# A change to a kernel

A Trainium2 kernel in raw Bass. Each change is traced through the code before it is run; then its result is given, and at the end why.

## The inputs

From the reference program:

~~~python
D_MODEL = 1024
BATCH = 1
SEQ = 128
DEPTH = 2
DEC_BATCH = 1
DEC_SEQ = 256
PAST_LEN = 128
GRID_W = 64
ROPE_BASE = 10000.0
DIFF_HEADS = 4
DIFF_DH = 64
DIFF_WIDTH = DIFF_HEADS * 2 * DIFF_DH
POOL_GROUPS = 4
POOL_WIDTH = D_MODEL - DIFF_WIDTH
POOL_GC = POOL_WIDTH // POOL_GROUPS
POOL_WINDOWS = (2, 4, 8, 16)
Q_BLOCK = 128
W_IN_A = 3 * DIFF_WIDTH + POOL_WIDTH
MLSTM_HEADS = 8
MLSTM_DH = D_MODEL // MLSTM_HEADS
MLSTM_CHUNK = 64
N_GATES = 4
W_IN_C = 4 * D_MODEL + N_GATES * MLSTM_HEADS
D_FF = 2816
N_EXPERTS = 8
TOP_K = 2
D_FF_EXPERT = 1792
LN_EPS = 1e-5
kernel_name = "diffattn_pool_mlstm_moe_prefix_dit_step"
~~~

The reference program's inputs, by name, type and shape:

~~~text
x_prompt: float32 [1, 128, 1024]
x_sample: float32 [1, 256, 1024]
c: float32 [1, 1024]
cache_k: float32 [1, 1, 4, 128, 128]
cache_v: float32 [1, 1, 4, 128, 128]
state_C: float32 [1, 1, 2, 8, 128, 128]
state_n: float32 [1, 1, 2, 8, 128]
state_m: float32 [1, 1, 2, 8]
c_ctx: float32 [1024]
ada_w: float32 [2, 1024, 6144]
ada_b: float32 [2, 6144]
ln_g: float32 [2, 2, 1024]
ln_b: float32 [2, 2, 1024]
w_in_a: float32 [1, 1024, 2048]
diff_lambda: float32 [1, 4, 64]
diff_norm_g: float32 [1, 128]
pool_w: float32 [1, 4, 128, 128]
pool_scale: float32 [1, 512]
w_out_a: float32 [1, 1024, 1024]
ffn_w_gu: float32 [1, 1024, 5632]
ffn_w_down: float32 [1, 2816, 1024]
w_in_c: float32 [1, 1024, 4128]
b_gates_c: float32 [1, 32]
mlstm_norm_g: float32 [1, 1024]
w_out_c: float32 [1, 1024, 1024]
router_w: float32 [1, 1024, 8]
router_b: float32 [1, 8]
moe_w_gu: float32 [1, 8, 1024, 3584]
moe_w_down: float32 [1, 8, 1792, 1024]
~~~

## The kernel

This version passes the check below. Parts that the changes do not touch are left out, as marked.

~~~python
import math
from contextlib import ExitStack
import numpy as np
import concourse.bass as bass
from concourse import mybir
D = 1024
KT = D // 128
T = 384
TT = T // 128
HA = 4
HM = 8
FF = 2816
FC = FF // 128
NE = 8
FE = 1792
MC = FE // 256
NBMAX = 18
ALPHA = 4.0 ** 0.25
EPS = 1e-5
LAM_INIT = 0.8 - 0.6 * math.exp(0.0)
BIG_NEG = -1e30
FAR = 4096.0
# ... lines 23 to 25 left out
RING = 6
LOOK = 5
MRING = 14
# ... lines 29 to 43 left out
U_OUTC = U_ADA_LATE + KT * (LATE[1] - LATE[0])
U_MOE = U_OUTC + KT
# ... lines 46 to 52 left out
S_MOE = split_count(U_MOE - 1)
UB = 6 * MC
# ... lines 55 to 61 left out
def constants():
    p = np.arange(128)
    cols = {}
    cols["ident"] = np.eye(128)
    t = np.arange(256)
    axis, half, freq = (p // 32) % 2, (p // 16) % 2, p % 16
# ... lines 68 to 76 left out
    for half in range(2):
# ... lines 78 to 81 left out
    cols["iota8"] = np.tile(np.arange(8), (128, 1))
    cols["iota16"] = np.tile(np.arange(16), (128, 1))
    cols["iota_far"] = np.tile(np.arange(128) + FAR, (128, 1))
    cols["small"] = np.tile(np.array([EPS, 1.0, 0.0]), (128, 1))
# ... lines 86 to 90 left out
    def pool(n_tokens):
        m = np.zeros((4, n_tokens, n_tokens), np.float32)
        for g, w in enumerate(WINDOWS):
            for to in range(n_tokens):
                lo, hi = max(to - w // 2, 0), min(to + w // 2 - 1, n_tokens - 1)
# ... lines 96 to 108 left out
        self.eng, self.sem, self.base, self.n = eng, sem, 0, 0
    def step(self, ins):
        ins.then_inc(self.sem, 1)
        self.n += 1
        self.eng.wait_ge(self.sem, self.base + self.n)
def backbone_step(nc, a, out, scr):
# ... lines 115 to 117 left out
    with ctx:
        def sb(name, shape, dt=f32):
            return ctx.enter_context(nc.sbuf_tensor(name, shape, dt))
        def sem(name):
            return ctx.enter_context(nc.semaphore(name))
# ... lines 123 to 125 left out
        X = sb("X", [128, TT, D])
        Hh = sb("Hh", [128, KT, T], f32r)
        Hl = sb("Hl", [128, KT, T], f32r)
        gate_bc = sb("gate_bc", [128, 2, 2, D])
# ... lines 130 to 134 left out
        abias = sb("abias", [128, 512])
# ... lines 136 to 140 left out
        mv = sb("mv", [128, TT, 2])
        rstd = sb("rstd", [128, TT])
# ... lines 143 to 155 left out
        slot_u = sb("slot_u", [128, TT, 2], u32)
        wts = sb("wts", [128, TT, 2])
        idx_u = sb("idx_u", [128, TT, 8], u32)
        NBIG = 16600
        BIG = sb("BIG", [128, NBIG])
        def C(name, parts=128, lo=0, n=None):
            o, w = CAT[name]
            n = w - lo if n is None else n
            return cst[0:parts, o + lo:o + lo + n]
        top = [0]
        def area(shape, at=None):
            if at is not None:
                top[0] = at
            n = int(np.prod(shape[1:]))
            v = BIG[0:shape[0], top[0]:top[0] + n]
            top[0] += n
            assert top[0] <= NBIG, top[0]
            if len(shape) == 2:
                return v
            names = "abcd"[:len(shape) - 1]
            kw = {names[i]: shape[1 + i] for i in range(1, len(names))}
            return v.rearrange(f"p ({' '.join(names)}) -> p {' '.join(names)}", **kw)
        XRAW = [11860, 12884, 13908, 14932, 2048, 3072, 4096, 5120]
        lng = area([128, D], 9216)
        lnb = area([128, D])
# ... lines 181 to 239 left out
        asum = area([128, TT, NE])
        rk = area([128, TT, NE])
        bb = area([128, 12, NE])
        wk = area([128, 2, TT, NE])
        slf = area([128, TT, 2])
        e2 = area([128, TT, 2])
        eid = area([1, 16, 2 * NE])
        assert top[0] <= XRAW[0]
        zero = area([128, D], 11264)
        sel = area([128, TT, 128], 1024)
        acum = area([128, 4, NE], 15956)
        rkc = area([128, 4, NE])
        hsn = [area([128, D], 0), None]
        gp = area([128, 2, 2, 256])
        yb = [area([128, D], 6144), None]
# ... lines 255 to 261 stand in the diff
        lo_made = sem("lo_made")
        unit_used = sem("unit_used")
        tile_done = sem("tile_done")
        x_loaded = sem("x_loaded")
# ... lines 266 to 269 left out
        dve_step = sem("dve_step")
# ... lines 271 to 316 left out
        var_made = sem("var_made")
        rstd_made = sem("rstd_made")
        normed = sem("normed")
        x_done = sem("x_done")
# ... lines 321 to 323 left out
        x_out = sem("x_out")
# ... lines 325 to 367 left out
        def stream(sp, first, last):
            for n in range(first, last):
                if n >= RING:
                    if n - RING in IS_ADA:
                        sp.wait_ge(unit_used, n - RING + 1)
                    else:
                        sp.wait_ge(lo_made, split_count(n - RING))
                src = source(n)
# ... lines 376 to 378 left out
                sp.dma_start(dst, src).then_inc(raw_full[n % RING], 16)
        class Splits:
            def __init__(self, eng, upper):
                self.eng, self.upper, self.n = eng, upper, 0
            def upto(self, last):
                while self.n <= min(last, U_MOE - 1):
# ... lines 385 to 388 left out
                    if self.upper:
                        if n >= RING:
                            self.eng.wait_ge(unit_used, n - RING + 1)
                        self.eng.wait_ge(raw_full[s], 16 * (n // RING + 1))
                        self.eng.activation(whi[:, s, :], raw[:, s, :], ACT.Copy).then_inc(hi_made, 1)
                    else:
                        self.eng.wait_ge(hi_made, split_count(n))
                        self.eng.tensor_tensor(wlo[:, s, :], raw[:, s, :], whi[:, s, :].bitcast(f32),
                                               ALU.subtract).then_inc(lo_made, 1)
                    self.n += 1
        def t_product(pe, n, w):
# ... lines 400 to 403 left out
            pe.wait_ge(lo_made, split_count(n))
# ... lines 405 to 409 left out
            last.then_inc(unit_used, 1)
# ... lines 411 to 418 left out
        def n_product(pe, n, sh, sl, first, final):
            pe.wait_ge(lo_made, split_count(n))
            for t in range(TT):
                last = n_tile(pe, n, t, sh, sl, first, final)
            last.then_inc(unit_used, 1)
        def n_last(pe, st, items):
            for t in range(TT):
                for i, (n, sh, sl) in enumerate(items):
                    if t == 0:
                        pe.wait_ge(lo_made, split_count(n))
                    last = n_tile(pe, n, t, sh, sl, False, i == len(items) - 1)
                    if t == TT - 1:
                        last.then_inc(unit_used, 1)
# ... lines 432 to 453 left out
        def pe_ada_vectors(pe):
# ... lines 455 to 457 left out
            pe.transpose(PS[:, 4, 64:128], lnrow, C("ident", 64, 0, 64)).then_inc(cond_step, 1)
# ... lines 459 to 495 left out
        def pe_ada_unit(s, q, k, n):
# ... lines 497 to 513 left out
            last.then_inc(unit_used, 1)
# ... lines 515 to 538 left out
        def act_ada_after(s, q, k):
            for x in gate_parts(q, k):
                grp, half = x // 2, x % 2
                s.eng.wait_ge(gate_spread, 4 * sum(1 for y in GATES if y < q) + x + 1)
                s.eng.activation(gate_bc[:, (q % 6) // 3, grp, 512 * half:512 * half + 512], PS[:, s.spread_bank(q), :],
                                 ACT.Copy).then_inc(gate_made, 1)
# ... lines 545 to 606 left out
        def act_mod(act, st, t, halves):
            sub, grp = st % 2, (1 if t == 0 else 0)
            for half in halves:
                before_turn(act, st, t, half + 1)
                for i in range(4 * half, 4 * half + 4):
                    last = act.activation(H32[:, i, 128 * t:128 * t + 128],
                                          PS[:, 2 * t + half, 128 * (i % 4):128 * (i % 4) + 128],
                                          ACT.Identity, bias=modc[:, 2 * sub, i, grp:grp + 1],
                                          scale=modc[:, 2 * sub + 1, i, grp:grp + 1])
# ... lines 616 to 632 left out
        def act_upper(act, st, t, half=None):
# ... lines 634 to 642 left out
        def dve_lower(dve, st, t, made, half=None):
# ... lines 644 to 653 left out
        def dve_norm_sum(dve, ch, st, t, src):
            sub, grp = st % 2, (1 if t == 0 else 0)
            lt = ltmp[:, t % 2, :].rearrange("p (a n) -> p a n", a=2)
            dve.tensor_tensor(lt, src, gate_bc[:, sub, grp, :].rearrange("p (a n) -> p a n", a=2),
                              ALU.mult).then_inc(nat_read, 1)
            if st:
                dve.wait_ge(x_done, TT * (st - 1) + t + 1)
            dve.wait_ge(nat_read, TT * st + t + 1)
            ch.step(dve.scalar_tensor_tensor(X[:, t, :], X[:, t, :], ALPHA, ltmp[:, t % 2, :], ALU.mult, ALU.add))
            for half in range(2):
                last = dve.bn_stats(stats[:, t, half, :], X[:, t, 512 * half:512 * half + 512])
            ch.step(last)
            dve.bn_aggr(mv[:, t, :], stats[:, t, :, :].rearrange("p a b -> p (a b)")).then_inc(var_made, 1)
        def dve_norm_scale(dve, st, t):
            dve.wait_ge(rstd_made, TT * st + t + 1)
            dve.tensor_scalar(X[:, t, :], X[:, t, :], mv[:, t, 0:1], rstd[:, t:t + 1],
                              ALU.subtract, ALU.mult).then_inc(normed, 1)
        def dve_norm(dve, ch, st, last, parts=True):
            src = lambda t: PS[:, 2 * t:2 * t + 2, :]
# ... lines 673 to 686 left out
        def act_rstd(act, ch, st, t):
            act.wait_ge(var_made, TT * st + t + 1)
            ch.step(act.activation(rstd[:, t:t + 1], mv[:, t, 1:2], ACT.Ln, bias=C("small", 128, 0, 1)))
            act.activation(rstd[:, t:t + 1], rstd[:, t:t + 1], ACT.Exp, scale=-0.5).then_inc(rstd_made, 1)
        def act_norm(act, ch, st, parts=True):
# ... lines 692 to 719 left out
        def pool_norm(pool, ch, st):
            pool.wait_ge(ln_in, 32 * (st + 1))
            for t in range(TT if st < 3 else TT - 1):
                if st < 2:
                    pool.wait_ge(hl_made, TT * (st + 2))
                elif st == 3:
                    pool.wait_ge(normed, TT * st + t + 1)
                ch.step(pool.tensor_tensor(X[:, t, :], X[:, t, :], lng, ALU.mult))
                pool.tensor_tensor(X[:, t, :], X[:, t, :], lnb, ALU.add).then_inc(x_done, 1)
# ... lines 729 to 880 left out
        def act_attn_exp(act, u):
# ... lines 882 to 885 left out
            for j in range(2):
                act.activation(pr[:, r, j, 0:nk], PS[:, b + j, 0:nk], ACT.Exp,
                               bias=att[:, r, j:j + 1], accum_out=att[:, r, 4 + j:5 + j]).then_inc(ex_made, 1)
        def act_attn_rs(act, ch, u):
# ... lines 890 to 892 left out
            ch.step(act.activation(rr[:, u % 2, :], summed_at(u), ACT.Ln, scale=1.0 / 128,
                                   bias=C("small", 128, 0, 1)))
# ... lines 895 to 901 left out
        def act_mixer0(act, ch, sp_):
            ada = Ada(act, "act", sp_, MID)
            for i, (kind, m) in enumerate(INA_ORDER):
# ... lines 905 to 908 left out
                if kind == "t":
                    act.wait_ge(unit_used, U_INA_T + i + 1)
                    b, freed, _ = b67(W_INA + m)
                    act.activation((qT if m < 4 else kT)[:, m % 4, :], PS[:, b, 0:T], ACT.Copy,
                                   scale=(0.125 if m < 4 else 1.0)).then_inc(freed, 1)
# ... lines 914 to 1134 left out
        def pe_mixer1(pe):
# ... lines 1136 to 1146 left out
            rows = [(g[0], t) for t in range(TT)] + [(g[4], t) for t in range(TT)] + [(g[5], 0), (n0r, 0)]
# ... lines 1148 to 1219 left out
            n_tile(pe, U_OUTC, 2, Hh[:, 0, :], Hl[:, 0, :], True, False).then_inc(unit_used, 1)
# ... lines 1221 to 1230 left out
            pe.transpose(PS[0:16, 7, 0:128], nfin, C("ident")).then_inc(nf_turned, 1)
# ... lines 1232 to 1236 left out
        def act_rows_a(act, ch):
            act.wait_ge(gates_mm, 1)
            act.activation(g[0], PS[0:16, 4, 0:T], ACT.Identity, bias=bgi[:, 0:1]).then_inc(gi_made, 1)
        def act_rows_b(act, ch):
            act.wait_ge(nab_made, 1)
            ch.step(act.activation(g[2], g[2], ACT.Exp))
            act.activation(g[2], g[2], ACT.Ln, bias=C("small", 16, 1, 1)).then_inc(soft_made, 1)
        def act_rows_c(act, ch):
            act.wait_ge(rows_made, 1)
            act.activation(g[4], g[3], ACT.Exp, scale=-1.0).then_inc(rows_exp, 1)
            act.activation(wint, g[2][:, 128:T], ACT.Exp, scale=-1.0, bias=m0c[:, 0:1]).then_inc(rows_exp, 1)
            act.activation(g[5][:, 0:128], g[0][:, 0:128], ACT.Exp, bias=gm[:, 1:2]).then_inc(rows_exp, 1)
        def dve_rows(dve, ch, sp_):
# ... lines 1250 to 1269 left out
            def pick(dst):
# ... lines 1271 to 1284 left out
        def act_mixer1(act, ch, sp_):
            sp_.upto(U_INC_T + RING - 1)
            act_rows_a(act, ch)
            for m in range(24):
                act.wait_ge(unit_used, U_INC_T + m + 1)
# ... lines 1290 to 1293 left out
                else:
                    act.activation(dst, PS[:, b, 0:T], ACT.Copy, scale=(1.0, SCL)[m // 8]).then_inc(freed, 1)
# ... lines 1296 to 1301 left out
            act.wait_ge(unit_used, U_ADA_LATE)
            act.wait_ge(x_done, 2 * TT)
            for t in range(TT):
                act.activation(V1[:, t, 0:4, 0:128], PS[:, 2 * t, :].rearrange("p (h n) -> p h n", h=4),
                               ACT.Copy).then_inc(v1_act, 1)
# ... lines 1307 to 1309 left out
            for i in range(NM + 3):
                if i < NM:
# ... lines 1312 to 1315 left out
                    for key in range(3):
                        last = act.activation(key_blocks(E[:, i % 2, :], d, key),
                                              key_rows(neg_rows[:, T * i:T * i + T], d, key), ACT.Exp,
                                              bias=nat[:, key, r:r + 1])
                    last.then_inc(e_made, 1)
                if 0 <= i - 1 < NM:
# ... lines 1322 to 1327 left out
                    act.activation(nfin[:, r:r + 1], PS[:, 7, 128:129], ACT.Copy).then_inc(co_made, 1)
                if i < NM and i % 2 == 0:
# ... lines 1330 to 1333 left out
                    for d in range(2):
                        last = act.activation(kw[:, d, :], PS[:, 4, 0:128], ACT.Identity,
                                              scale=nat[:, 6, 8 * d + h:8 * d + h + 1], bias=C("small", 128, 2, 1))
                    last.then_inc(kw_made, 1)
                if i >= 2 and i % 2 == 0 and i // 2 <= HM:
# ... lines 1339 to 1341 left out
                    act.activation(hrs, hrs, ACT.Exp, scale=-0.5).then_inc(hrstd, 1)
                if i < NM:
                    ada.units(2)
                if i >= 3 and i % 2 == 1:
                    h = (i - 3) // 2
                    act.wait_ge(ht_made, h + 1)
                    act.activation(Hh[:, h, :], ht[:, :], ACT.Copy).then_inc(mh_hi, 1)
# ... lines 1349 to 1353 left out
            act.activation(nfT, PS[0:16, 7, 0:128], ACT.Copy).then_inc(nf_made, 1)
            ada.after_last(range(6, 8))
        def dve_mixer1(dve, ch, sp_):
# ... lines 1357 to 1362 left out
            dve.wait_ge(unit_used, U_ADA_LATE)
            dve.wait_ge(x_done, 2 * TT)
# ... lines 1365 to 1369 left out
            for i in range(NM + 3):
# ... lines 1371 to 1420 left out
                if i >= 3 and i % 2 == 1:
# ... lines 1422 to 1426 left out
                    dve.tensor_tensor(Hl[:, h, :], ht[:, :], Hh[:, h, :].bitcast(f32), ALU.subtract).then_inc(mh_lo, 1)
# ... lines 1428 to 1441 left out
        def pool_mixer1(pool, ch):
            pool.wait_ge(gates_mm, 1)
            pool.wait_ge(x_done, 2 * TT)
# ... lines 1445 to 1456 left out
            for j in range(RING):
                pool.wait_ge(unit_used, U_INC_N + j + 3)
                for dst, rows in ((neg_rows, "neg"), (wgt_rows, "wgt")):
                    at = 1024 * j
                    if rows == "neg" or j < 4:
                        pool.dma_start(dst[:, at:at + 1024],
                                       scr[rows].rearrange("(o u) t -> o (u t)", o=1)[0:1, at:at + 1024]
                                       .to_broadcast([128, 1024])).then_inc(row_in[j // 3 if rows == "neg" else j // 2], 16)
# ... lines 1465 to 1474 left out
            for u in range(NM):
# ... lines 1476 to 1479 left out
                pool.dma_start(out["C"][0, 0, d, h], Co[:, d, 0:128]).then_inc(c_out[d], 16)
# ... lines 1481 to 1486 left out
        route_step = sem("route_step")
# ... lines 1488 to 1490 left out
        moe_full = [raw_full[(U_MOE + r) % RING] for r in range(RING)] + [sem(f"moe_full{r}") for r in range(RING, MRING)]
        tok_in = [sem("tok_in_a"), sem("tok_in_b")]
        tok_turned = [sem("tok_turned_a"), sem("tok_turned_b")]
# ... lines 1494 to 1498 left out
        eguh_made = [sem("eguh_made_a"), sem("eguh_made_b")]
        egul_made = [sem("egul_made_a"), sem("egul_made_b")]
        y_made = [sem("y_made_a"), sem("y_made_b")]
        yb_free = [sem("yb_free_a"), sem("yb_free_b")]
# ... lines 1503 to 1509 stand in the diff
            E_ORDER += [("gu", c, q) for q in range(4)]
            if c < MC - 1:
                E_ORDER += [("dn", c - 1, q) for q in range(2)]
        E_ORDER += [("dn", c, q) for c in (MC - 2, MC - 1) for q in range(2)]
        assert len(E_ORDER) == UB and UB % MRING == 0
        slot = lambda v: (U_MOE + v) % RING
        def moe_raw(v):
            r = v % MRING
            return raw[:, (U_MOE + r) % RING, :] if r < RING else xraw[r - RING]
        HN_BANKS = ((6, 7), (2, 3), (4, 5))
        def pe_logits(pe, t):
            wait_h32(pe, 3, t)
            for k in range(KT):
                last = pe.matmul(PS[:, 0, NE * t:NE * t + NE], H32[:, k, 128 * t:128 * t + 128], rwt[:, k, :],
                                 start=(k == 0), stop=(k == KT - 1))
            if t == TT - 1:
                last.then_inc(route_step, 1)
# ... lines 1527 to 1532 left out
        def pe_route(pe):
            pe.wait_ge(route_step, 3)
            pe.matmul(PS[:, 1, 0:4 * NE], C("small", 128, 1, 1).to_broadcast([128, 128]), acum.rearrange("p t e -> p (t e)"), start=True, stop=False,
                      skip_group_check=True)
            pe.matmul(PS[:, 1, 0:3 * NE], C("strict"), asum.rearrange("p t e -> p (t e)"), start=False, stop=True,
                      skip_group_check=True).then_inc(route_step, 1)
# ... lines 1539 to 1545 left out
            last.then_inc(tok_turned[0], 1)
# ... lines 1547 to 1551 left out
        def act_route(act, ch):
            act.wait_ge(route_step, 2)
            act.activation(e2[:, :, 1:2], e2[:, :, 0:1], ACT.Exp).then_inc(gap_exp, 1)
            act_tokens(act, 0, 0, False)
        def dve_route(dve, ch):
# ... lines 1557 to 1559 left out
            dve.wait_ge(route_step, 1)
# ... lines 1561 to 1565 left out
            dve.tensor_tensor(e2[:, :, 0:1], top8[:, :, 1:2], top8[:, :, 0:1], ALU.subtract).then_inc(route_step, 1)
# ... lines 1567 to 1577 left out
            dve.tensor_tensor(acum[:, 3, :], acum[:, 2, :], asum[:, 2, :], ALU.add).then_inc(route_step, 1)
            dve.wait_ge(route_step, 4)
# ... lines 1580 to 1583 left out
                last = dve.tensor_scalar(sel[:, t, :], C("iota_far"), slf[:, t, 0:1], None, ALU.is_equal)
            last.then_inc(sel_made, 1)
            dve.tensor_copy(rkc, PS[:, 1, 0:4 * NE].rearrange("p (t e) -> p t e", t=4)).then_inc(sel_made, 1)
# ... lines 1587 to 1593 left out
        def pool_table(pool, ch):
# ... lines 1595 to 1604 left out
            over, over2, dbl, sgl, cd, cs, cap, near, far = (bb[:, i, :] for i in range(9))
# ... lines 1606 to 1623 left out
            ch.step(pool.tensor_tensor(far, cs, sgl, ALU.subtract))
            ch.step(pool.tensor_scalar(far, far, 128.0, 128.0, ALU.mult, ALU.add))
            ch.step(pool.tensor_scalar(over, cd, 256.0, None, ALU.mult))
            ch.step(pool.tensor_tensor(far, far, over[:, 7:8].to_broadcast([128, NE]), ALU.add))
            ch.step(pool.tensor_tensor(far, far, cap, ALU.subtract))
            ch.step(pool.tensor_tensor(far, far, near, ALU.subtract))
            ch.step(pool.tensor_tensor(rk, rank, bc3(cap), ALU.subtract))
# ... lines 1631 to 1633 left out
            ch.step(pool.tensor_tensor(rk, rk, rank, ALU.add))
            for kk in range(2):
                last = pool.tensor_tensor(wk[:, kk], oh[:, kk], rk, ALU.mult)
            ch.step(last)
            w6 = wk.rearrange("p k t e -> p (k t) e")
# ... lines 1639 to 1651 stand in the diff
            ch.step(pool.tensor_tensor(eid[:, :, 8:12], eid[:, :, 8:12], eid[:, :, 12:16], ALU.add))
            ch.step(pool.tensor_tensor(eid[:, :, 8:10], eid[:, :, 8:10], eid[:, :, 10:12], ALU.add))
            ch.step(pool.tensor_scalar(eid[:, :, 6:7], eid[:, :, 7:8], -float(NE), None, ALU.mult))
            ch.step(pool.tensor_tensor(eid[:, :, 8:9], eid[:, :, 8:9], eid[:, :, 9:10], ALU.add))
# ... lines 1656 to 1661 stand in the diff
            n = eng.value_load(ctl[0:1, 1:2], min_val=2, max_val=12)
            return n2, n
        def sp_experts(sp):
            def load(e, v):
                kind, c, q = E_ORDER[v]
                dst = moe_raw(v)
                if kind == "gu":
                    for side in range(2):
                        src = a["moe_w_gu"][0, bass.ds(e, 1), 256 * q:256 * q + 256,
                                            FE * side + 256 * c:FE * side + 256 * c + 256]
                        yield (dst.rearrange("p (k n) -> p k n", k=2)[:, :, 256 * side:256 * side + 256],
                               src.rearrange("a (k p) n -> p (a k) n", p=128))
                else:
                    row = 256 * c + 128 * q
                    yield dst, a["moe_w_down"][0, bass.ds(e, 1), row:row + 128, :].rearrange("a p n -> p (a n)")
            for v in range(UB):
                if v < RING:
                    sp.wait_ge(lo_made, S_MOE - RING + v + 1)
                elif v >= MRING:
                    sp.wait_ge(lo_made, S_MOE - MRING + v + 1)
                elif v == RING:
                    sp.wait_ge(mh_lo, HM)
                    sp.wait_ge(m_out, 32)
                elif v == RING + 5:
                    sp.wait_ge(hn_turned, 6)
                for dst, src in load(0, v):
                    sp.dma_start(dst, src).then_inc(moe_full[v % MRING], 16)
            n2, n = passes(sp)
            with sp.Fori(0, n) as j:
                e = sp.value_load(ctl[0:1, bass.ds(j + 2, 1)], min_val=0, max_val=NE - 1)
                for v in range(UB):
# ... lines 1693 to 1701 stand in the diff
            here = sum(per[x] for x in range(v % UB + 1) if x % MRING == v % MRING)
            if v % MRING < RING:
                here += 16 * sum(1 for n in range(U_MOE) if n % RING == (U_MOE + v % MRING) % RING)
            return here + (total if v >= UB else 0), total
        def act_unit_hi(act, v, p=0):
            first, per = full_value(v)
            if v < RING and isinstance(p, int):
                act.wait_ge(unit_used, U_MOE - RING + v + 1)
            act.wait_ge(moe_full[v % MRING], p * per + first)
            act.activation(whi[:, slot(v), :], moe_raw(v), ACT.Copy).then_inc(hi_made, 1)
        def dve_unit_lo(dve, v, p=0):
            dve.wait_ge(hi_made, p * UB + (S_MOE + v + 1))
            dve.tensor_tensor(wlo[:, slot(v), :], moe_raw(v), whi[:, slot(v), :].bitcast(f32), ALU.subtract
                              ).then_inc(lo_made, 1)
        def token_banks(b, twin):
            if twin:
                return ((1, 7), (0, 6))[b]
            return (4 + 2 * b, 5 + 2 * b)
        def gu_cols(x, xx, b, c):
# ... lines 1721 to 1727 stand in the diff
                    act.wait_ge(etr_made[b], (p - b) * MC + (c + 1))
                    act.activation(gu_cols(gu_h, Hh, b, c),
                                   PS[:, 6 * b + c % 2, 0:256].rearrange("p (q n) -> p q n", q=2), ACT.Copy
                                   ).then_inc(eguh_made[b], 1)
            for w, (kind, c, q) in enumerate(E_ORDER):
                act.wait_ge(unit_used, p * UB + (U_MOE + w + 1))
                if kind == "gu" and q == 3:
                    for b in blocks_:
                        act.activation(gp[:, b, c % 2, :], PS[:, 6 * b + c % 2, 0:256], ACT.Silu
                                       ).then_inc(esilu_made[b], 1)
                if kind == "gu" and q == 1 and c >= 1:
# ... lines 1739 to 1748 stand in the diff
                               ).then_inc(y_made[b], 1)
        def turn_at(b, twin):
            return (("dn", MC - 2, 0), ("dn", MC - 1, 0))[b] if twin else ("gu", MC - 1, 3)
        def act_tokens(act, b, n, twin):
            act.wait_ge(tok_turned[b], n + 1)
            for i, bank in enumerate(token_banks(b, twin)):
                act.activation(Hh[:, 4 * i:4 * i + 4, 128 * b:128 * b + 128],
                               PS[:, bank, :].rearrange("p (k n) -> p k n", k=4), ACT.Copy).then_inc(hsh_made[b], 1)
        def dve_tokens(dve, b, n, twin):
            for i, bank in enumerate(token_banks(b, twin)):
                dve.wait_ge(hsh_made[b], 2 * n + (i + 1))
                dve.tensor_tensor(Hl[:, 4 * i:4 * i + 4, 128 * b:128 * b + 128],
                                  PS[:, bank, :].rearrange("p (k n) -> p k n", k=4),
                                  Hh[:, 4 * i:4 * i + 4, 128 * b:128 * b + 128].bitcast(f32), ALU.subtract
                                  ).then_inc(hsl_made[b], 1)
        def act_experts(act):
            act_pass(act, 0, False, (0, 1))
# ... lines 1766 to 1774 stand in the diff
                    dve.wait_ge(eguh_made[b], (p - b) * MC + (c + 1))
                    dve.tensor_tensor(gu_cols(gu_l, Hl, b, c),
                                      PS[:, 6 * b + c % 2, 0:256].rearrange("p (q n) -> p q n", q=2),
                                      gu_cols(gu_h, Hh, b, c).bitcast(f32), ALU.subtract).then_inc(egul_made[b], 1)
            for w, (kind, c, q) in enumerate(E_ORDER):
                if kind == "gu" and q == 3:
                    for b in blocks_:
                        dve.wait_ge(esilu_made[b], (p - b) * MC + (c + 1))
                        dve.tensor_tensor(gp[:, b, c % 2, :], gp[:, b, c % 2, :], PS[:, 6 * b + c % 2, 256:512],
                                          ALU.mult).then_inc(eprod_made[b], 1)
                if kind == "gu" and q == 1 and c >= 1:
# ... lines 1786 to 1803 stand in the diff
                    pe.wait_ge(eprod_made[b], (p - b) * MC + (c + 1))
                    for r in range(2):
                        last = pe.transpose(PS[:, 6 * b + c % 2, 128 * r:128 * r + 128],
                                            gp[:, b, c % 2, 128 * r:128 * r + 128], C("ident"))
                    last.then_inc(etr_made[b], 1)
            for w, (kind, c, q) in enumerate(E_ORDER):
                s = slot(w)
                if w == 0:
                    pe.wait_ge(hsl_made[0], 2 * p + 2)
                    if twin:
                        pe.wait_ge(hsl_made[1], 2 * p)
                    elif n2 is not None:
                        pe.wait_ge(hsl_made[1], 2 * n2 + 2)
                if kind == "dn" and q == 0:
                    for b in blocks_:
                        pe.wait_ge(egul_made[b], (p - b) * MC + (c + 1))
                    if c == 0 and not isinstance(p, int):
                        pe.wait_ge(y_made[0], p)
                        if n2 is None:
                            pe.wait_ge(yb_free[1], p)
                pe.wait_ge(lo_made, p * UB + (S_MOE + w + 1))
# ... lines 1825 to 1837 left out
                                                 start=(c == 0 and q == 0 and lhs is h and wt is whi),
                                                 stop=(c == MC - 1 and q == 1 and lhs is l))
                last.then_inc(unit_used, 1)
                if kind == "gu" and q == 1 and c >= 1:
# ... lines 1842 to 1847 stand in the diff
        def pe_tokens(pe, b, n, twin):
            pe.wait_ge(tok_in[b], n * 16 + 16 * b)
            banks = token_banks(b, twin)
            for k in range(KT):
                last = pe.transpose(PS[:, banks[k // 4], 128 * (k % 4):128 * (k % 4) + 128],
                                    hsn[b][:, 128 * k:128 * k + 128], C("ident"))
            last.then_inc(tok_turned[b], 1)
        def pe_experts(pe):
            pe_pass(pe, 0, False, (0, 1))
# ... lines 1857 to 1874 stand in the diff
            pool.dma_start(hsn[0], tok[128:256, :]).then_inc(tok_in[0], 16)
            pool.dma_start(hsn[1], tok[256:384, :]).then_inc(tok_in[1], 16)
            pool.sem_inc(yb_free[1], 1)
            def fetch(b, turned_, at):
                pool.wait_ge(tok_turned[b], turned_)
                pool.sem_inc(pool_pass, 1)
                pool.dma_start(hsn[b], tok[bass.ds(at, 128), :]).then_inc(tok_in[b], 16)
            def store(b, made, at):
                pool.wait_ge(y_made[b], made)
                pool.sem_inc(pool_pass, 1)
                pool.dma_start(tok[bass.ds(at, 128), :], yb[b]).then_inc(y_out[b], 16)
            def stored(b, made):
                pool.wait_ge(y_out[b], made * 16)
                pool.sem_inc(yb_free[b], 1)
            pool.wait_ge(y_made[0], 1)
            pool.sem_inc(pool_pass, 1)
            pool.dma_start(tok[0:128, :], yb[0]).then_inc(y_out[0], 16)
            pool.wait_ge(y_out[0], 16)
            pool.sem_inc(yb_free[0], 1)
            pool_norm(pool, ch, 2)
            pool_norm_load(pool, 3)
            with pool.Fori(1, n2 + 1) as p:
                fetch(0, p + 1, p * 256 + 128)
                fetch(1, p, p * 256 + 256)
                store(0, p + 1, p * 256 - 128)
# ... lines 1900 to 1935 stand in the diff
            for v in range(RING - OUT_LAST):
                act_unit_hi(act, v)
            act_norm(act, ch, 2, parts=False)
            for v in range(RING - OUT_LAST, RING):
# ... lines 1940 to 1950 stand in the diff
            for v in range(RING - OUT_LAST):
# ... lines 1952 to 1968 stand in the diff
            pool.wait_ge(c_out[0], 16 * HM)
            pool.wait_ge(c_out[1], 16 * HM)
            pool.wait_ge(m_out, 32)
# ... lines 1972 to 1978 stand in the diff
            pe_experts(pe)
        block = ctx.enter_context(nc.Block())
        @block.sync
        def _(sp):
# ... lines 1983 to 1987 left out
            for i, name in enumerate(("ln_g", "ln_b")):
# ... lines 1989 to 1993 left out
            sp.dma_start(X[:, 0, :], a["x_prompt"][0]).then_inc(x_loaded, 16)
            for t in range(2):
                sp.dma_start(X[:, 1 + t, :], a["x_sample"][0, 128 * t:128 * t + 128, :]).then_inc(x_loaded, 16)
# ... lines 1997 to 2003 left out
        def _(act):
# ... lines 2005 to 2007 left out
            act.dma_start(rbb[:, :], a["router_b"][0:1, :].to_broadcast([128, NE])).then_inc(par_loaded, 16)
# ... lines 2009 to 2020 left out
            act.activation(pcol[:, :], PS[:, 4, 16:29], ACT.Copy).then_inc(cond_step, 1)
# ... lines 2022 to 2027 left out
            act.activation(lams[0:1, 2:4], lams[0:1, 0:2], ACT.Exp).then_inc(lam_step, 1)
# ... lines 2029 to 2044 left out
        def _(dve):
# ... lines 2046 to 2051 left out
            dve.tensor_reduce(lams[0:1, 0:2], lq, AX.X, ALU.add).then_inc(lam_step, 1)
# ... lines 2053 to 2077 left out
        def _(pool):
# ... lines 2079 to 2099 left out
            for j in range(NBMAX + 1):
                pool.dma_start(scr["tok"][128 * j:128 * j + 128, :], zero).then_inc(zeroed, 16)
# ... lines 2102 to 2107 left out
        def _(pe):
# ... lines 2109 to 2114 left out
            pe.matmul(PS[:, 5, 0:1], C("small", 1, 1, 1).to_broadcast([1, 128]), lams[0:1, 1:2], start=True, stop=True).then_inc(lam_step, 1)
# ... lines 2116 to 2147 left out
    scr = {n: nc.dram_tensor(f"scr_{n}", (128 * (NBMAX + 1), D), mybir.dt.float32).ap() for n in ("tok",)}
# ... lines 2149 to 2153 left out
~~~

## The check

Each version is built for the chip and then run in the instruction-level simulator with its race detector on. The run must end, and the outputs must be finite and agree with the reference within bounds. A version can fail by a data race, a semaphore race, a deadlock, NaN or inf, wrong values, a read of memory that it has not written, or a refusal by the build. The simulator fills memory that was never written with NaN and refuses most reads of bytes that still belong to an earlier tile.

## Change 1, to the kernel above

~~~diff
--- before.py
+++ after.py
@@ -255,7 +255,10 @@
         xraw = [area([128, D], o) for o in XRAW]
         hsn[1] = area([128, D], 7168)
         yb[1] = area([128, D])
-        Yg = area([128, TT, 2, D], 3072)
+        pick_n = area([128, TT, 128], 1536)
+        pick = area([128, TT, 128], 16088)
+        pick_tmp = area([128, 128])
+        Yg = [[hsn[0], hsn[1]], [yb[1], gate_bc[:, 0, 0, :]], [gate_bc[:, 0, 1, :], xraw[0]]]
         PS = ctx.enter_context(nc.psum_tensor("PS", [128, 8, 512], f32))
         raw_full = [sem(f"raw_full{r}") for r in range(RING)]
         hi_made = sem("hi_made")
@@ -1503,7 +1506,8 @@
         y_out = [sem("y_out_a"), sem("y_out_b")]
         y_back = [sem(f"y_back{t}") for t in range(TT)]
         y_mixed = sem("y_mixed")
-        x_last = sem("x_last")
+        last_raw = sem("last_raw")
+        y_summed = sem("y_summed")
         pool_pass = sem("pool_pass")
         E_ORDER = [("gu", 0, q) for q in range(4)]
         for c in range(1, MC):
@@ -1639,13 +1643,16 @@
             for m in (4, 2, 1):
                 ch.step(pool.tensor_tensor(w6[:, :, 0:m], w6[:, :, 0:m], w6[:, :, m:2 * m], ALU.add))
             for kk in range(2):
-                pool.tensor_copy(slot_u[:, :, kk:kk + 1], wk[:, kk, :, 0:1])
+                last = pool.tensor_copy(slot_u[:, :, kk:kk + 1], wk[:, kk, :, 0:1])
+            ch.step(last)
+        def pool_counts(pool, ch):
+            cd, cs, mark = bb[:, 4, :], bb[:, 5, :], bb[:, 10, :]
             k16 = C("iota16", 1).unsqueeze(2).to_broadcast([1, 16, NE])
             pool.tensor_copy(ctl_f[0:1, 0:1], cd[0:1, 7:8])
             ch.step(pool.tensor_tensor(ctl_f[0:1, 1:2], cd[0:1, 7:8], cs[0:1, 7:8], ALU.add))
-            ch.step(pool.tensor_scalar(cs[0:1, :], cs[0:1, :], cd[0:1, 7:8], None, ALU.add))
+            ch.step(pool.tensor_scalar(mark[0:1, :], cs[0:1, :], cd[0:1, 7:8], None, ALU.add))
             pool.tensor_tensor(eid[:, :, 0:NE], k16, cd[0:1, :].unsqueeze(1).to_broadcast([1, 16, NE]), ALU.subtract)
-            ch.step(pool.tensor_tensor(eid[:, :, NE:2 * NE], k16, cs[0:1, :].unsqueeze(1).to_broadcast([1, 16, NE]),
+            ch.step(pool.tensor_tensor(eid[:, :, NE:2 * NE], k16, mark[0:1, :].unsqueeze(1).to_broadcast([1, 16, NE]),
                                        ALU.subtract))
             ch.step(pool.tensor_scalar(eid, eid, 0.0, None, ALU.is_ge))
             ch.step(pool.tensor_tensor(eid[:, :, 8:16], eid[:, :, 8:16], eid[:, :, 0:8], ALU.add))
@@ -1656,6 +1663,30 @@
             ch.step(pool.tensor_tensor(eid[:, :, 8:9], eid[:, :, 8:9], eid[:, :, 6:7], ALU.add))
             ch.step(pool.tensor_scalar(ctl_f[0:1, 2:18].unsqueeze(2), eid[:, :, 8:9], float(NE - 1), None, ALU.min))
             pool.tensor_copy(ctl[:, :], ctl_f[:, :]).then_inc(route_step, 1)
+        def pool_pick(pool, ch):
+            over, over2, cd, cs = (bb[:, i, :] for i in (0, 1, 4, 5))
+            ch.step(pool.tensor_scalar(over, cd, 256.0, -FAR, ALU.mult, ALU.add))
+            ch.step(pool.tensor_scalar(over2, cs, 128.0, None, ALU.mult))
+            ch.step(pool.tensor_tensor(over, over, over2, ALU.add))
+            for kk in range(2):
+                last = pool.tensor_tensor(slf[:, :, kk:kk + 1], wk[:, kk, :, 0:1],
+                                          over[:, 7:8].unsqueeze(1).to_broadcast([128, TT, 1]), ALU.subtract)
+            ch.step(last)
+            ch.step(pool.tensor_scalar(e2, slf, FAR, None, ALU.is_lt))
+            ch.step(pool.tensor_tensor(e2, e2, wts[:, :, :], ALU.mult))
+            for t in range(TT):
+                for kk, dst in ((0, pick_n[:, t, :]), (1, pick_tmp)):
+                    last = pool.tensor_scalar(dst, C("iota_far"), slf[:, t, kk:kk + 1], wts[:, t, kk:kk + 1],
+                                              ALU.is_equal, ALU.mult)
+                ch.step(last)
+                ch.step(pool.tensor_tensor(pick_n[:, t, :], pick_n[:, t, :], pick_tmp, ALU.add))
+            for t in range(1, TT):
+                for kk in range(2):
+                    last = pool.tensor_scalar(row_w(t, kk), C("ident"), e2[:, t, kk:kk + 1], None, ALU.mult)
+            last.then_inc(route_step, 1)
+        def row_w(t, kk):
+            i = 2 * (t - 1) + kk
+            return abias[:, 128 * i:128 * i + 128]
         def passes(eng):
             eng.wait_ge(route_step, 5)
             n2 = eng.value_load(ctl[0:1, 0:1], min_val=1, max_val=5)
@@ -1693,9 +1724,6 @@
                     sp.wait_ge(lo_made, j * UB + (S_MOE + UB - MRING + v + 1))
                     for dst, src in load(e, v):
                         sp.dma_start(dst, src).then_inc(moe_full[v % MRING], 16)
-            for v in range(RING):
-                sp.wait_ge(lo_made, n * UB + (S_MOE + UB - MRING + v + 1))
-                sp.sem_inc(moe_full[v % MRING], 32)
         def full_value(v):
             per = [32 if E_ORDER[x][0] == "gu" else 16 for x in range(UB)]
             total = sum(per[x] for x in range(UB) if x % MRING == v % MRING)
@@ -1721,7 +1749,7 @@
             if b == 0:
                 return x[:, c % 2, 0:256].rearrange("p (q n) -> p q n", q=2)
             return xx[:, 2 * (c % 2):2 * (c % 2) + 2, 256:384]
-        def act_pass(act, p, twin, nxt):
+        def act_pass(act, p, twin, nxt, last=False):
             blocks_ = range(2 if twin else 1)
             def product_hi(c):
                 for b in blocks_:
@@ -1739,10 +1767,21 @@
                     product_hi(c - 1)
                 if kind == "dn" and q == 0 and c == MC - 2:
                     product_hi(MC - 1)
-                act_unit_hi(act, w + RING, p)
+                if not last or w + RING < UB:
+                    act_unit_hi(act, w + RING, p)
+                if last and w == 22:
+                    act.wait_ge(route_step, 7)
+                    act.activation(pick.rearrange("p t n -> p (t n)"), PS[:, 4, 0:TT * 128], ACT.Copy
+                                   ).then_inc(route_step, 1)
+                if last and w == 33:
+                    act_weight(act, 0)
                 for b in nxt:
                     if (kind, c, q) == turn_at(b, twin):
                         act_tokens(act, b, p - b + 1, twin)
+            if last:
+                act.wait_ge(yb_free[0], p + 1)
+                act.activation(yb[0][:, 0:512], PS[:, 2, :], ACT.Copy).then_inc(last_raw, 1)
+                return
             for b in blocks_:
                 act.wait_ge(yb_free[b], p - b + 1)
                 act.activation(yb[b].rearrange("p (a n) -> p a n", a=2), PS[:, 2 + 2 * b:4 + 2 * b, :], ACT.Copy
@@ -1766,9 +1805,10 @@
             n2, n = passes(act)
             with act.Fori(1, n2 + 1) as p:
                 act_pass(act, p, True, (0, 1))
-            with act.Fori(n2 + 1, n + 1) as p:
+            with act.Fori(n2 + 1, n) as p:
                 act_pass(act, p, False, (0,))
-        def dve_pass(dve, p, twin, nxt):
+            act_pass(act, n, False, (), last=True)
+        def dve_pass(dve, p, twin, nxt, last=False, ch=None):
             blocks_ = range(2 if twin else 1)
             def product_lo(c):
                 for b in blocks_:
@@ -1786,18 +1826,57 @@
                     product_lo(c - 1)
                 if kind == "dn" and q == 0 and c == MC - 2:
                     product_lo(MC - 1)
-                dve_unit_lo(dve, w + RING, p)
+                if not last or w + RING < UB:
+                    dve_unit_lo(dve, w + RING, p)
+                if last and UB - RING <= w < UB - RING + 3:
+                    mix_step(dve, ch, w - UB + RING)
                 for b in nxt:
                     if (kind, c, q) == turn_at(b, twin):
                         dve_tokens(dve, b, p - b + 1, twin)
-        def dve_experts(dve):
+            if last:
+                dve.wait_ge(unit_used, p * UB + (U_MOE + UB))
+                dve.wait_ge(yb_free[0], p + 1)
+                dve.tensor_copy(yb[0][:, 512:D], PS[:, 3, :]).then_inc(last_raw, 1)
+        def mix_step(dve, ch, i):
+            y = Yg[0][0]
+            if i == 0:
+                dve.wait_ge(y_mixed, 1)
+                ch.step(dve.scalar_tensor_tensor(y, Yg[0][1], e2[:, 0, 1:2], y, ALU.mult, ALU.add))
+            elif i == 1:
+                ch.step(dve.tensor_tensor(y, y, gate_bc[:, 1, 1, :], ALU.mult))
+            else:
+                dve.wait_ge(x_done, 2 * TT + 1)
+                ch.step(dve.scalar_tensor_tensor(X[:, 0, :], X[:, 0, :], ALPHA, y, ALU.mult, ALU.add))
+        LAST_BANK = (4, 6, 0)
+        def last_sum(dve, ch, t):
+            dve.wait_ge(y_summed, t + 1)
+            dve.wait_ge(x_done, 2 * TT + t + 1)
+            src = PS[:, LAST_BANK[t]:LAST_BANK[t] + 2, :].rearrange("p a n -> p (a n)")
+            yg = xraw[2 + t]
+            ch.step(dve.tensor_tensor(yg, src, gate_bc[:, 1, 1 if t == 0 else 0, :], ALU.mult))
+            dve.scalar_tensor_tensor(X[:, t, :], X[:, t, :], 1.0 if t == 0 else ALPHA, yg, ALU.mult, ALU.add,
+                                     accum_out=mv[:, t, 0:1]).then_inc(var_made, 1)
+        def act_last_rstd(act, ch, t):
+            act.wait_ge(var_made, TT * 3 + t + 1)
+            ch.step(act.activation(mv[:, t, 1:2], mv[:, t, 0:1], ACT.Copy, scale=-1.0 / D))
+            ch.step(act.activation(Yg[0][1], X[:, t, :], ACT.Square, bias=mv[:, t, 1:2], accum_out=rstd[:, t:t + 1]))
+            ch.step(act.activation(rstd[:, t:t + 1], rstd[:, t:t + 1], ACT.Ln, bias=C("small", 128, 0, 1), scale=1.0 / D))
+            act.activation(rstd[:, t:t + 1], rstd[:, t:t + 1], ACT.Exp, scale=-0.5).then_inc(rstd_made, 1)
+        def last_norm(dve, ch, t, cols):
+            dve.wait_ge(rstd_made, TT * 3 + t + 1)
+            for lo, hi in cols:
+                x = X[:, t, lo:hi]
+                ch.step(dve.scalar_tensor_tensor(x, x, mv[:, t, 1:2], lng[:, lo:hi], ALU.add, ALU.mult))
+                dve.scalar_tensor_tensor(x, x, rstd[:, t:t + 1], lnb[:, lo:hi], ALU.mult, ALU.add).then_inc(x_done, 1)
+        def dve_experts(dve, ch):
             dve_pass(dve, 0, False, (0, 1))
             n2, n = passes(dve)
             with dve.Fori(1, n2 + 1) as p:
                 dve_pass(dve, p, True, (0, 1))
-            with dve.Fori(n2 + 1, n + 1) as p:
+            with dve.Fori(n2 + 1, n) as p:
                 dve_pass(dve, p, False, (0,))
-        def pe_pass(pe, p, twin, nxt, n2=None):
+            dve_pass(dve, n, False, (), True, ch)
+        def pe_pass(pe, p, twin, nxt, n2=None, final=False):
             blocks_ = range(2 if twin else 1)
             def turn_product(c):
                 for b in blocks_:
@@ -1842,6 +1921,11 @@
                     turn_product(c - 1)
                 if kind == "dn" and q == 0 and c == MC - 2:
                     turn_product(MC - 1)
+                if final and w == 20:
+                    pe.wait_ge(route_step, 6)
+                    for t in range(TT):
+                        last = pe.transpose(PS[:, 4, 128 * t:128 * t + 128], pick_n[:, t, :], C("ident"))
+                    last.then_inc(route_step, 1)
                 for b in nxt:
                     if (kind, c, q) == turn_at(b, twin):
                         pe_tokens(pe, b, p - b + 1, twin)
@@ -1857,18 +1941,40 @@
             n2, n = passes(pe)
             with pe.Fori(1, n2 + 1) as p:
                 pe_pass(pe, p, True, (0, 1))
-            with pe.Fori(n2 + 1, n + 1) as p:
+            with pe.Fori(n2 + 1, n) as p:
                 pe_pass(pe, p, False, (0,), n2)
+            pe_pass(pe, n, False, (), n2, final=True)
+            def rows(t, kk):
+                if kk == 0:
+                    pe.wait_ge(y_back[t], 32)
+                for half in range(2):
+                    pe.matmul(PS[:, LAST_BANK[t] + half, :], row_w(t, kk), Yg[t][kk][:, 512 * half:512 * half + 512],
+                              start=(kk == 0), stop=False)
+            def block(t):
+                for half in range(2):
+                    last = pe.matmul(PS[:, LAST_BANK[t] + half, :], pick[:, t, :], yb[0][:, 512 * half:512 * half + 512],
+                                     start=(t == 0), stop=True)
+                last.then_inc(y_summed, 1)
+            rows(1, 0)
+            pe.wait_ge(route_step, 8)
+            pe.wait_ge(last_raw, 2)
+            block(0)
+            rows(1, 1)
+            block(1)
+            rows(2, 0)
+            rows(2, 1)
+            block(2)
         def pool_experts(pool, ch):
             tok = scr["tok"]
             pool_table(pool, ch)
             pool.wait_ge(hn_copied, 6)
-            n2, n = passes(pool)
             pool.wait_ge(zeroed, 16 * (NBMAX + 1))
             for t in range(TT):
                 for kk in range(2):
                     pool.indirect_dma_start(tok, bass.IndirectOffsetOnAxis(ap=slot_u[:, t, kk:kk + 1], axis=0),
                                             Hn[:, t, :], None).then_inc(scattered, 16)
+            pool_counts(pool, ch)
+            n2, n = passes(pool)
             pool.wait_ge(scattered, 96)
             pool.sem_inc(yb_free[0], 1)
             pool.wait_ge(tok_turned[0], 1)
@@ -1900,36 +2006,39 @@
                 store(1, p, p * 256)
                 stored(0, p + 1)
                 stored(1, p)
-            with pool.Fori(n2 + 1, n + 1) as p:
+            pool_pick(pool, ch)
+            with pool.Fori(n2 + 1, n) as p:
                 fetch(0, p + 1, n2 * 128 + p * 128 + 128)
                 store(0, p + 1, n2 * 128 + p * 128)
                 stored(0, p + 1)
-            pool.wait_ge(tok_turned[0], n + 2)
+            def gather(t, kk):
+                pool.indirect_dma_start(Yg[t][kk], None, tok,
+                                        bass.IndirectOffsetOnAxis(ap=slot_u[:, t, kk:kk + 1], axis=0)
+                                        ).then_inc(y_back[t], 16)
+            pool.wait_ge(tok_turned[0], n + 1)
             pool.sem_inc(pool_pass, 1)
-            for t in range(TT):
+            pool.wait_ge(tok_turned[1], n2 + 1)
+            pool.sem_inc(pool_pass, 1)
+            for t in range(TT - 1):
                 for kk in range(2):
-                    pool.indirect_dma_start(Yg[:, t, kk, :], None, tok,
-                                            bass.IndirectOffsetOnAxis(ap=slot_u[:, t, kk:kk + 1], axis=0)
-                                            ).then_inc(y_back[t], 16)
+                    gather(t, kk)
+            gather(TT - 1, 0)
+            pool.wait_ge(lo_made, n * UB + (S_MOE + UB - MRING + RING + 1))
+            pool.sem_inc(pool_pass, 1)
+            gather(TT - 1, 1)
         def act_weight(act, t):
             act.wait_ge(y_back[t], 32)
-            act.activation(Yg[:, t, 0, :], Yg[:, t, 0, :], ACT.Identity, scale=wts[:, t, 0:1],
+            act.activation(Yg[t][0], Yg[t][0], ACT.Identity, scale=e2[:, t, 0:1],
                            bias=C("small", 128, 2, 1)).then_inc(y_mixed, 1)
-        def mixed(dve, ch, t):
-            dve.wait_ge(y_mixed, t + 1)
-            ch.step(dve.scalar_tensor_tensor(Yg[:, t, 0, :], Yg[:, t, 1, :], wts[:, t, 1:2], Yg[:, t, 0, :],
-                                             ALU.mult, ALU.add))
-            return Yg[:, t, 0, :].rearrange("p (a n) -> p a n", a=2)
         def tail_sp(sp):
             sp_experts(sp)
             for t in range(TT):
-                if t < TT - 1:
-                    sp.wait_ge(x_done, 3 * TT + t + 1)
-                else:
-                    sp.wait_ge(x_last, 1)
                 dst = out["yp"][0] if t == 0 else out["ys"][0, 128 * (t - 1):128 * t, :]
-                sp.dma_start(dst, X[:, t, :]).then_inc(x_out, 16)
-            sp.wait_ge(x_out, 48)
+                for i, (lo, hi) in enumerate(OUT_COLS[t]):
+                    sp.wait_ge(x_done, 3 * TT + t + i + 1)
+                    sp.dma_start(dst[:, lo:hi], X[:, t, lo:hi]).then_inc(x_out, 16)
+            sp.wait_ge(x_out, 64)
+        OUT_COLS = (((0, D),), ((0, D),), ((0, 512), (512, D)))
         def tail_act(act, ch, sp_):
             act_mixer1(act, ch, sp_)
             sp_.upto(U_MOE - 1)
@@ -1940,11 +2049,9 @@
                 act_unit_hi(act, v)
             act_route(act, ch)
             act_experts(act)
-            for t in range(TT):
-                act_weight(act, t)
             log_exp(act)
             for t in range(TT):
-                act_rstd(act, ch, 3, t)
+                act_last_rstd(act, ch, t)
         def tail_dve(dve, ch, sp_):
             dve_mixer1(dve, ch, sp_)
             sp_.upto(U_MOE - 1)
@@ -1952,17 +2059,14 @@
                 dve_unit_lo(dve, v)
             dve_norm(dve, ch, 2, U_MOE, parts=False)
             dve_route(dve, ch)
-            dve_experts(dve)
-            dve_norm_sum(dve, ch, 3, 0, mixed(dve, ch, 0))
-            dve_norm_sum(dve, ch, 3, 1, mixed(dve, ch, 1))
-            dve_norm_scale(dve, 3, 0)
-            dve_norm_sum(dve, ch, 3, 2, mixed(dve, ch, 2))
-            dve_norm_scale(dve, 3, 1)
-            dve_norm_scale(dve, 3, 2)
+            dve_experts(dve, ch)
             dve.wait_ge(ln_in, 32 * 4)
-            dve.wait_ge(normed, 4 * TT)
-            ch.step(dve.tensor_tensor(X[:, TT - 1, :], X[:, TT - 1, :], lng, ALU.mult))
-            dve.tensor_tensor(X[:, TT - 1, :], X[:, TT - 1, :], lnb, ALU.add).then_inc(x_last, 1)
+            last_sum(dve, ch, 0)
+            last_sum(dve, ch, 1)
+            last_norm(dve, ch, 0, OUT_COLS[0])
+            last_sum(dve, ch, 2)
+            last_norm(dve, ch, 1, OUT_COLS[1])
+            last_norm(dve, ch, 2, OUT_COLS[2])
         def tail_pool(pool, ch):
             pool_bias(pool, LATE[0])
             pool_mixer1(pool, ch)
@@ -1972,7 +2076,6 @@
             pool.wait_ge(mh_lo, HM)
             pool_norm_load(pool, 2)
             pool_experts(pool, ch)
-            pool_norm(pool, ch, 3)
         def tail_pe(pe):
             pe_mixer1(pe)
             pe_route(pe)
~~~

### Trace

1. The hunks, in order.
 - Areas: `pick_n` at 1536..1920, `pick` at 16088..16472, `pick_tmp` at 16472..16600. `Yg` becomes six separate buffers.
 - Semaphores: `last_raw` and `y_summed` replace `x_last`.
 - `pool_table` is split. `pool_counts` writes `mark` (bb row 10) instead of changing `cs`. `pool_pick` and `row_w` (in `abias`) are new.
 - SP: the trailing `sem_inc` on `moe_full` is removed.
 - ACT, DVE, PE: the single-block loop ends at n, and pass n is peeled with `last` or `final`. New are `mix_step`, `last_sum`, `act_last_rstd`, `last_norm`, and PE `rows` and `block`.
 - Pool: scatters precede `pool_counts`; `pool_pick` follows the twin loop; the gathers move into the last pass.
 - Tail: four output stores, `x_out` 64, and no `pool_norm` 3.

2. Areas. NBIG is 16600 and `pick_tmp` ends exactly there, so the assert holds. `gp` follows `hsn[0]`, so it spans 1024..2048 and b=1 owns 1536..2048. `pick_n` is therefore inside `gp[:, 1]`. Can a twin pass still be using it? Pool ran `store(1, n2, ...)`, which waits `y_made[1]` at n2. ACT gives that only after `unit_used` for all 42 units, so PE's last transpose of `gp[:, 1]` is done. Later passes use b=0 only. `row_w` takes 4*128 = 512 columns, the width of `abias`. The late users of `abias` are left out, but belong to units before U_MOE.

3. `pool_counts`. Pool used to reach the scatters after `route_step` 5; now `slot_u` is covered by `ch.step(last)`. The counts do not read anything the scatters write, and no other engine needs `passes` before finishing static pass 0. The `cs` row stays intact because `mark` receives the sum. `eid` gets the same values as before.

4. Block arithmetic. Pass p > n2 stores at `n2 * 128 + p * 128`, so the last block begins at 128(n2+n) = 256·cd7 + 128·cs7. `pool_pick` forms over = 256cd - FAR + 128cs, so slf = slot - base + FAR. Equality with `iota_far` picks row slot - base. `is_lt` FAR marks slots of earlier blocks, and e2 becomes weight or 0. The values are integers below 2^24, so fp32 is exact. Every dependent pair has a `ch.step`, and the reuse of `pick_tmp` follows the stepped add.

5. Trip counts. If n = n2, peeled pass n would repeat a twin pass. The bounds are n2 in 1..5 and n in 2..12, and the routing lines are partly left out. With 768 assignments over eight experts and twins mostly for the crowded ones, some singles are expected. This stays a small data risk.

6. Token counts. `tok_turned[0]` is 1 from routing and 2 after pass 0, so it is p+2 after pass p. Pass n no longer turns, so it ends at n+1, which is Pool's wait. The last `fetch`, at p = n-1, loads the block for pass n. `tok_turned[1]` ends at n2+1, also as waited. `yb_free[0]` is n+1 after pass n-1 is stored, which matches the wait `p + 1` at p = n. PE's `y_made[0]` wait is n, given by pass n-1.

7. Weight ring. In the last pass `w + RING < UB` stops hi and lo at unit 41. SP's n trips load passes 1..n exactly. Nobody now waits for the removed increments. The gather into `xraw[0]` uses ring slot 6, last held by unit 34. Pool waits `lo_made` at n*UB + S_MOE + 42-14+6+1, that is 35 units, so unit 34 has been read by both ACT (hi first) and DVE.

8. The other gather targets. `hsn[0]` and `hsn[1]` are free after the two `tok_turned` waits. `yb[1]` is free after `stored(1, n2)`. `gate_bc[:, 0]` served stage 2, whose DVE reads precede routing. Stage 3 uses `gate_bc[:, 1]`, which is untouched. `tok` rows are read after `stored(0, p + 1)` for pass n-1. Block n is never stored, so its rows hold finite inputs that e2 = 0 cancels. Padding rows are zero, so the zero terms add no NaN.

9. E_ORDER: w=20 is dn(2,0), 22 is gu(4,0), 33 is dn(4,1). PE at 20 waits `route_step` 6 and writes bank 4. The last pass uses banks 0, 1, 2, 3. Earlier tokens in banks 4 and 5 were consumed before `hsl_made` 2p+2, and a preceding twin output in 4 and 5 was read by ACT before this pass's `eguh_made`, which PE reached through `egul_made`. ACT at 22 waits 7, copies 384 columns and gives 8. Is there a cycle? PE needs only units already prepared (ACT has done w+6), and Pool's 6 depends on pass n2 only.

10. ACT at w=33 waits `y_back[0]` 32. Pool issues those gathers before its `lo_made` wait, so no cycle forms. DVE at w=36 waits `y_mixed` 1. Its reads of e2 are ordered through ACT's wait on `route_step` 7. Units 36..38 do not depend on the result of `mix_step`.

11. Final matmuls. rows(1,0) writes banks 6 and 7 with `start=True`, and rows(1,1) and block(1) accumulate. block(0) starts banks 4 and 5 after `route_step` 8. Banks 0 and 1 for t=2 were last read before `egul_made` for c=5 and c=6, which PE waited on at dn. By the PSUM page of the Trainium skill, `first_mm` clears only its own bank, so interleaving other banks is harmless. `yb[0]` has two writers, ACT from bank 2 and DVE from bank 3, both counted by `last_raw` 2. DVE reads banks 4, 5, then 6, 7, then 0, 1, each after its own `y_summed` value; PE never returns to a bank after that value. Diagonal lhsT gives weight times row; `pick` [slot, token] as lhsT gives token rows.

12. Arithmetic of the norm. For t=0 `mix_step` already did ALPHA*X + gated y, so `last_sum` uses 1.0; the others use ALPHA. ACT forms -sum/D, squares X + that with an accumulated sum, then Ln with scale 1/D and eps, then Exp(-0.5). `last_norm` gives (x-mean)*g, times rstd, plus b. The scratch `Yg[0][1]` was last read in `mix_step` 0, before `var_made`. DVE scratch `xraw[2..4]` held units 36..38, already lowered. One PSUM input per DVE instruction is legal. `accum_out` on `scalar_tensor_tensor` is a form whose acceptance by the builder is not printed.

13. `x_done`. DVE increments it to 10 in `last_norm` 0, then `last_sum` 2 waits 9. Could DVE's own increment stand in for Pool's ninth? Pool's stage-2 norm precedes `pool_pick` on its in-order queue, and DVE already waited `y_summed`, which follows PE's wait on `route_step` 6. All nine are present first. SP waits 10, 11, 12, 13, matching 1+1+2 increments. `var_made` and `rstd_made` continue from 9. `ln_in` 128 is waited before `lng` and `lnb` are used. `x_out` 4*16 = 64.

14. Names: `pick` inside `dve_rows` and `block` and `rows` inside `pe_experts` are local. `OUT_COLS` and `LAST_BANK` are set before any engine body runs. `last` is a parameter in ACT and DVE, whose loops do not assign it; PE names its flag `final`.

15. Weighing. No certain fault was found. The residual risks are n = n2, the hidden lifetime of `abias` and columns 16088..16600, and builder acceptance of the accumulator form. The riskiest new access is the gather into `xraw[0]`, closed by Pool's `lo_made` wait for unit 34. The forecast is a pass.

Verdict before the run: it passes the check (chance of passing: 80 in 100).

### Result

The version passed the check. It also gave the right result on a Trainium2 chip.

## Why change 1 passed

A near version failed with a data race:

~~~text
RaceCondition: Single-core race (core 0)
WRITE(BIG) without proper synchronization with prior op READ(BIG) which is DVE instruction #1169, but this WRITE is only synchronized with DVE instructions through #1168.
Prior Instruction I-5865 : DVE TensorScalarPtr wait:S[dve_step]>=162 out=[dt.float32@X_set:[[3072, 128], [1, 1024]], dt.float32@mv_set:[[6, 128], [1, 1]]] in=[dt.float32@X_set:[[3072, 128], [1, 1024]], 1, dt.float32@BIG_set+13908:[[16600, 128], [1, 1024]]] op0=AluOpType.mult reverse0=False op1=AluOpType.add reverse1=False apply_transpose=False is_tensor_scalar_addr=False is_scalar_tensor_tensor=True is_tensor_tensor_scan=False negate_second_output=False  update:S[var_made]++1
[cut]
~~~

From that version to this one:

~~~diff
--- before.py
+++ after.py
@@ -260,5 +260,4 @@
         pick_tmp = area([128, 128])
         Yg = [[hsn[0], hsn[1]], [yb[1], gate_bc[:, 0, 0, :]], [gate_bc[:, 0, 1, :], xraw[0]]]
-        yg = xraw[2]
         PS = ctx.enter_context(nc.psum_tensor("PS", [128, 8, 512], f32))
         raw_full = [sem(f"raw_full{r}") for r in range(RING)]
@@ -1854,4 +1853,5 @@
             dve.wait_ge(x_done, 2 * TT + t + 1)
             src = PS[:, LAST_BANK[t]:LAST_BANK[t] + 2, :].rearrange("p a n -> p (a n)")
+            yg = xraw[2 + t]
             ch.step(dve.tensor_tensor(yg, src, gate_bc[:, 1, 1 if t == 0 else 0, :], ALU.mult))
             dve.scalar_tensor_tensor(X[:, t, :], X[:, t, :], 1.0 if t == 0 else ALPHA, yg, ALU.mult, ALU.add,
~~~

The easiest place to break is the scratch `yg` in `last_sum`. Its second instruction, `dve.scalar_tensor_tensor(X[:, t, :], ..., yg, ...)`, reads `yg` and only increments `var_made`; no DVE wait follows. The next call's waits, `y_summed` and `x_done`, are raised by PE and Pool and do not cover that read.

In the near version `yg = xraw[2]` served all three calls. The message names the prior read: scalar 1, output at `X_set` offset 0, input `BIG_set+13908`. That is the t=0 call on `xraw[2]`, DVE #1169. The unordered write is not printed; it is likely the `tensor_tensor` of `last_sum(dve, ch, 1)`. The rule comes from the message: a later DVE write over bytes an earlier DVE instruction reads must be synchronised with that instruction, and here only #1168 was covered.

`yg = xraw[2 + t]` gives offsets 13908, 14932 and 2048, so no call overwrites another's operand. Those slots held units 36, 37 and 38, whose last readers, the hi and lo passes, are finished. The in-place X updates are covered too: `last_norm` waits `rstd_made`, which ACT raises only after `var_made`.

The near version on a chip: not run. The Trainium skill describes a drain between DVE ops and a measured stale read-after-write, but does not settle this write-after-read.

The trace in hindsight. The forecast was right. Steps 7 to 13 carried it, with counts that recompute: 35 lowered units, `x_done` 10 to 13, `x_out` 64. Step 12 came closest to the real risk with "DVE scratch `xraw[2..4]` held units 36..38, already lowered", but looked only at the old contents and never asked whether one `last_sum` may overwrite the scratch of the previous one. Step 5 rested on a guess about n against n2, step 2 on left-out users of `abias`, and step 12 left builder acceptance of `accum_out` open. The pass settles the accumulator form, and the other two for this input.

To carry over. When a helper called once per tile writes a scratch and its last read of it carries no wait on its own engine, check that the next call either uses other bytes or comes behind a wait or an explicit drain that covers that read; waits on PE and Pool counts do not cover it unless those counts are themselves raised behind a wait for that read.
